# A change to a kernel

A Trainium2 kernel in raw Bass. Each change is traced through the code before it is run; then its result is given, and at the end why.

## The inputs

From the reference program:

~~~python
D_MODEL = 1024
BATCH = 1
SEQ = 128
DEPTH = 2
DEC_BATCH = 1
DEC_SEQ = 512
PAST_LEN = 128
GRID_W = 64
BLOCK = 128
ROPE_BASE = 10000.0
EPS = 1e-6
N_Q_HEADS = 8
N_KV_HEADS = 2
HEAD_DIM = 64
ATT_Q = N_Q_HEADS * HEAD_DIM
ATT_KV = N_KV_HEADS * HEAD_DIM
N_RET_HEADS = 4
RET_DK = 128
RET_DV = 128
RET_W = N_RET_HEADS * RET_DK
N_MLP_GROUPS = 4
MLP_W = 512
MLP_GC = MLP_W // N_MLP_GROUPS
N_BRANCH = 3
IN_COLS = ATT_Q + 2 * ATT_KV + 4 * RET_W + 2 * MLP_W + N_BRANCH * D_MODEL
N_MOD = 6
N_EXPERTS = 16
N_EXPERT_GROUPS = 4
EXPERTS_PER_GROUP = N_EXPERTS // N_EXPERT_GROUPS
TOP_K = 2
EXPERT_FF = 512
MOE_BLOCK = 128
kernel_name = 'hybrid_diffusion_prefix_trunk_step'
~~~

The reference program's inputs, by name, type and shape:

~~~text
x_prompt: float32 [1, 128, 1024]
x_sample: float32 [1, 512, 1024]
cache_k: float32 [1, 2, 128, 2, 64]
cache_v: float32 [1, 2, 128, 2, 64]
state_ret_fwd: float32 [1, 2, 4, 128, 128]
state_ret_bwd: float32 [1, 2, 4, 128, 128]
c: float32 [1, 1024]
c_ctx: float32 [1024]
w_mod: float32 [2, 1024, 6144]
b_mod: float32 [2, 6144]
norm1: float32 [2, 1024]
norm2: float32 [2, 1024]
w_in: float32 [2, 1024, 6912]
q_norm: float32 [2, 64]
k_norm: float32 [2, 64]
ret_decay_fwd: float32 [2, 4]
ret_decay_bwd: float32 [2, 4]
ret_gn: float32 [2, 512]
mlp_norm: float32 [2, 512]
w_spatial: float32 [2, 4, 128, 128]
b_spatial: float32 [2, 4, 128]
w_att_o: float32 [2, 512, 1024]
w_ret_o: float32 [2, 512, 1024]
w_mlp_o: float32 [2, 512, 1024]
w_out: float32 [2, 1024, 1024]
w_router: float32 [1024, 16]
b_router: float32 [16]
w_gate: float32 [2, 16, 1024, 512]
w_up: float32 [2, 16, 1024, 512]
w_down: float32 [2, 16, 512, 1024]
~~~

## The kernel

This version passes the check below. Parts that the changes do not touch are left out, as marked.

~~~python
from contextlib import ExitStack
import numpy as np
import concourse.bass as bass
from concourse import mybir
F32 = mybir.dt.float32
U32 = mybir.dt.uint32
F32R = mybir.dt.float32r
ALU = mybir.AluOpType
ACT = mybir.ActivationFunctionType
AX = mybir.AxisListType
P = 128
D = 1024
KD = D // P
LAYERS = 2
NT = 5
NS = 4
PROMPT = NT - 1
T = NT * P
GRID_W = 64
EPS = 1e-6
HQ, HKV, DH = 8, 2, 64
HR = 4
NMOD = 6
IN_COLS = 6912
C_QR, C_MU, C_GATE = 768, 2816, 3840
NE, NG, EPG = 16, 4, 4
FF = 512
NBLK = 26
NTAB = NBLK + 2
OVER_PAIRS = (NBLK - NE) // 2
HALF = 2048
RAW, HIGH = 8, 5
HALVES = 6 * NE
# ... lines 34 to 40 stand in the diff
STATES = [(0, 0), (0, 1), (0, 2), (1, 3), (1, 2), (1, 1), (0, PROMPT), (1, PROMPT)]
def rope_table(dim):
    rows = NS * P // GRID_W
    r = np.repeat(np.arange(rows, dtype=np.float32), GRID_W)
    c = np.tile(np.arange(GRID_W, dtype=np.float32), rows)
    half = dim // 2
    inv = np.float32(10000.0) ** (-np.arange(0, half, 2, dtype=np.float32) / np.float32(half))
    ar, ac = r[:, None] * inv, c[:, None] * inv
# ... lines 49 to 51 left out
    return both.reshape(NS, P, 2 * dim).transpose(1, 0, 2).reshape(P, -1)
def shape_tables():
    i = np.arange(P, dtype=np.float32)
    row = np.broadcast_to(i, (P, P))
    col = row.T
    persistent = [np.eye(P), (col < row), np.ones((P, P)), rope_table(DH), rope_table(P),
                  np.stack([P - 1 - i, i], 1), np.broadcast_to(np.arange(NE), (P, NE)),
                  np.broadcast_to(np.arange(NE) // EPG, (P, NE)),
                  i[:, None] + P * np.arange(NT)[None, :],
                  np.broadcast_to(P * np.arange(1, NT), (P, NT - 1)),
                  np.broadcast_to(np.arange(NTAB), (P, NTAB)), row]
# ... lines 63 to 68 left out
    def __init__(self, sem, per, before=0):
        self.sem, self.per, self.before = sem, per, before
# ... lines 71 to 74 left out
        self.eng, self.sem, self.n = eng, sem, 0
# ... lines 76 to 80 left out
    def do(self, ins):
        self.mark(ins)
        self.settle()
def trunk(nc, I, O):
    with ExitStack() as ctx:
        def sem(name):
            return ctx.enter_context(nc.semaphore(name))
        def signal(name, per, before=0):
            return Signal(sem(name), per, before)
# ... lines 90 to 117 left out
        ps = ctx.enter_context(nc.psum_tensor("ps", [P, 8, 512], F32))
        def w_(a, n):
            return work[:, a:a + n]
        e_raw = [ring_lo[:, n * HALF:(n + 1) * HALF] for n in range(RAW)]
        slot = [ring_lo[:, s * SLOT:(s + 1) * SLOT] for s in range(4)] + [w_(0, SLOT), w_(SLOT, SLOT)]
# ... lines 123 to 126 left out
        ident = take(const, P)
        before = take(const, P)
# ... lines 129 to 158 left out
        psums = take(small, 40)
        recip = take(small, 40)
        scT = take(small, 16)
        mean_var = take(small, 2 * HR)
        v_cache = take(small, P)
        assert at[0] <= 3900, at[0]
        xr = w_(0, NT * D).rearrange("p (t d) -> p t d", t=NT)
        attT = branch[:, 0:4 * T].rearrange("p (c t) -> p c t", c=4)
# ... lines 167 to 180 left out
        mod_ev = sem("mod_ev")
# ... lines 182 to 187 left out
        MODT = 2 * NMOD
        NGRP = MODT // 4
        mixer = [("q", 0), ("kv", 1), ("qr", 2), ("kr", 0), ("vr", 2), ("mods", 1), ("mods", 2),
                 ("gr", 0), ("mu", 1), ("mv", 3),
                 ("o0", 2), ("g00", 1), ("g01", 0), ("o1", 3), ("g10", 1), ("g11", 0),
                 ("o2", 2), ("g20", 1), ("g21", 0), ("out0", 3), ("out1", 1)]
        high_slot = {"qr": 3, "kr": 1, "vr": 3}
        guest = {1: "kr", 3: "vr"}
# ... lines 196 to 203 stand in the diff
                planned(("mod", l, 4 * g + j), mod_slot[g][j])
        planned_group(0, 0)
        for l in range(LAYERS):
            for name, s in mixer:
                if name == "mods":
                    planned_group(l, s)
                else:
                    planned((l, name), s)
            if l + 1 < LAYERS:
                planned_group(l + 1, 0)
            expert_base[l] = list(uses)
            plan.append(("experts", l))
            uses = [u + OVER_PAIRS for u in uses]
        full = [sem(f"slot{s}_full") for s in range(6)]
# ... lines 218 to 237 left out
        hr_g = signal("h_joined", 2)
        z_p = signal("z_product", 25)
        z_a = signal("z_taken", 25)
        qk_v = signal("qk_ready", NT)
        kv_out = signal("kv_out", 32)
        rr_v = signal("ret_roped", NS)
        qt_p = signal("qk_turned", 6)
        qt_a = signal("qkT_ready", 6)
        s_p = signal("scores", 40)
# ... lines 247 to 257 stand in the diff
        st_a = signal("start_states", 2)
        st_out = signal("state_out", 32)
        rq_p = signal("ret_q_turned", NT)
        rk_p = signal("ret_k_turned", NT)
        rq_v = signal("ret_qT", NT)
        rk_a = signal("ret_kT", NT)
        in_p = signal("inner_product", NT)
        in_v = signal("inner_ready", NT)
# ... lines 266 to 348 left out
        def w(eng, sig, l, n):
            eng.wait_ge(sig.sem, sig.at(l, n))
# ... lines 351 to 353 left out
        def full_at(key):
            return 16 * (use_of[key] + 1)
        def last_read(key):
            if key[0] == "mod":
                return mod_mm, NGRP * key[1] + key[2] // 4 + 1
            l, name = key
            z = {"q": (z_p, 2 * NT - 1), "kv": (z_p, 2 * NT), "qr": (z_p, 3 * NT), "kr": (z_p, 4 * NT),
# ... lines 361 to 369 left out
        @block.sync
        def _(sp):
            def load(s, src, nk, cols):
                sp.dma_start(slot[s][:, 0:nk * cols].rearrange("p (k c) -> p k c", k=nk), src).then_inc(full[s], 16)
            def rows(ap):
                return ap.rearrange("(k p) c -> p k c", p=P)
            def source(key):
# ... lines 377 to 384 stand in the diff
                c0 = {"q": 0, "kv": 512, "qr": C_QR, "kr": C_QR + 512, "vr": C_QR + 1024, "gr": C_QR + 1536,
                      "mu": C_MU, "mv": C_MU + 512}.get(name)
                if c0 is None:
                    c0 = C_GATE + D * int(name[1]) + 512 * int(name[2])
                cols = 256 if name == "kv" else 512
                return rows(I["w_in"][l, :, c0:c0 + cols]), KD, cols
            def expert(l, e, half):
                for i, (nm, nk, cols) in enumerate((("w_gate", KD, FF), ("w_up", KD, FF), ("w_down", 4, D))):
                    src = I[nm][l:l + 1, bass.ds(e, 1)].rearrange("o e (k p) c -> p (o e k) c", p=P)
                    yield 3 * half + i, src, nk, cols
            def read_before(l, n, j, s):
                if s % 3 < 2:
                    w_loop(sp, a_p, a_p.at(l, 2 * (n - 2) + 1 + s % 3) + 4 * j)
                else:
                    w_loop(sp, y_p, y_p.at(l, 2 * (n - 2) + 2) + 4 * j)
            def load_half(l, n):
                kind, e, h = turns[n]
                src = I[f"w_{kind}"][l, e]
                nk = 2 if kind == "down" else 4
                src = src[nk * P * h:nk * P * (h + 1), :]
                sp.dma_start(e_raw[n % RAW], src.rearrange("(p k) c -> p (k c)", k=nk)
                             ).then_inc(half_in[n % RAW].sem, 16)
            held = [None] * 6
            for key in plan:
                if key[0] != "experts":
                    s = slot_of[key]
                    if held[s] is not None:
# ... lines 412 to 419 stand in the diff
                    if n < RAW:
                        sp.wait_ge(*last_read(held[n // 2]))
                    else:
                        w(sp, eh_p, l, n - RAW + 1)
                    load_half(l, n)
                w(sp, eh_p, l, HALVES)
                n_over = sp.value_load(slots_u[0:1, N_OVER:N_OVER + 1], min_val=0, max_val=9)
                with sp.If(n_over > 0):
                    for half in range(2):
                        e = sp.value_load(slots_u[0:1, E_OVER + half:E_OVER + half + 1], min_val=0, max_val=NE - 1)
                        for s, src, nk, cols in expert(l, e, half):
                            load(s, src, nk, cols)
                    with sp.Fori(1, OVER_PAIRS) as j:
                        for half in range(2):
                            e = sp.value_load(slots_u[0:1, bass.ds(2 * j + (E_OVER + half), 1)],
                                              min_val=0, max_val=NE - 1)
                            for s, src, nk, cols in expert(l, e, half):
                                read_before(l, half, j, s)
                                load(s, src, nk, cols)
                with sp.Else():
                    for s in range(6):
                        sp.sem_inc(full[s], 16 * OVER_PAIRS)
                w(sp, y_p, l, 2 * NB2)
                held = [None] * 6
        xn = w_(6144, NT * D).rearrange("p (t d) -> p t d", t=NT)
        sq1 = w_(5120, D)
        zr = w_(0, NT * 3 * 512).rearrange("p (t i c) -> p t i c", t=NT, i=3)
# ... lines 447 to 456 stand in the diff
        kdec = [w_(8704, 512), w_(9216, 512)]
        o_tmp = w_(8704, 512)
        sb_st = [w_(9728 + 512 * n, 512) for n in range(NS)]
        sf_st = [w_(11776 + 512 * n, 512) for n in range(NS)]
        rqT, rqTf, rqTb, rkT = (w_(13824 + 512 * n, 512).rearrange("p (h i) -> p h i", h=HR) for n in range(4))
        inner = [w_(15872 + 512 * b, 512).rearrange("p (h i) -> p h i", h=HR) for b in range(2)]
        sgr = w_(16896, 512)
# ... lines 464 to 470 left out
        gate1 = w_(15232, 2 * D).rearrange("p (s d) -> p s d", s=2)
        xh = hT[:, :].rearrange("p (t d) -> p t d", t=NT)
        out_tmp = w_(13312, 512)
        sq2 = w_(13824, D)
        h2 = w_(0, NT * D).rearrange("p (t d) -> p t d", t=NT)
        shift2 = [w_(5120, D), branch[:, 5120:6144]]
        gain2 = [w_(6144, D), branch[:, 6144:7168]]
        norm2_row = w_(7168, D)
# ... lines 479 to 487 left out
        xb = [w_(8192 + D * b, D) for b in range(2)]
        xbT = [w_(10240 + D * b, D) for b in range(2)]
# ... lines 490 to 492 left out
        yb = [w_(15360 + D * b, D) for b in range(2)]
        y1 = [w_(11264 + 2 * D * b, D) for b in range(2)]
        y2 = [w_(11264 + 2 * D * b + D, D) for b in range(2)]
        gate2 = w_(15360, 2 * D).rearrange("p (s d) -> p s d", s=2)
        exb = [w_(10240 + D * b, D) for b in range(2)]
        ehd = w_(16384, FF)
        eyb = [branch[:, D * b:D * (b + 1)] for b in range(2)]
# ... lines 500 to 523 left out
        def heads(a):
            return a.rearrange("p (h i) -> p h i", h=HR)
        def bank(b, n=512):
            return ps[:, b, 0:n]
        def two(b):
            return ps[:, b:b + 2, :].rearrange("p b c -> p (b c)")[:, 0:T]
# ... lines 530 to 535 left out
        def tok(tt):
            return slice(tt * P, (tt + 1) * P)
        @block.tensor
        def _(pe):
            def mm(out, lhsT, rhs, k, n):
                return pe.matmul(out, lhsT, rhs, start=(k == 0), stop=(k == n - 1))
            def mod_group(l, g, b):
                pe.wait_ge(bias_in[g], 16 * (l + 1))
                for j in range(4):
                    key = ("mod", l, 4 * g + j)
                    pe.wait_ge(full[slot_of[key]], full_at(key))
                for k in range(KD):
                    for j in range(4):
                        wt = slot[slot_of["mod", l, 4 * g + j]]
                        pe.matmul(ps[32 * j:32 * j + 2, b, :], scT[:, k:16:KD], wt[:, k * 512:(k + 1) * 512],
                                  start=(k == 0), stop=False)
                bias = mod_area(l, g)[0]
                for j in range(4):
                    i = pe.matmul(ps[32 * j:32 * j + 2, b, :], ones[32 * j:32 * j + 1, 0:2],
                                  bias[32 * j:32 * j + 1, :], start=False, stop=True)
                i.then_inc(mod_mm, 1)
            pe.wait_ge(cond_in, 16 * 3)
            pe.transpose(ps[:, 7, 0:16], cond_rows, ident[0:16, 0:16]).then_inc(cond_t, 1)
            pe.wait_ge(cond_s, 1)
            mod_group(0, 0, 4)
            for l in range(LAYERS):
                def loaded(name):
                    s = slot_of[l, name]
                    pe.wait_ge(full[s], full_at((l, name)))
# ... lines 565 to 568 left out
                pe.wait_ge(mod_ev, MODT * l + 4)
                w(pe, aux_in, l, aux_in.per)
                w(pe, modr_in, l, 32)
                pe.transpose(ps[:, 4, 0:40], mod_rows, ident[0:40, 0:40]).then_inc(au_p.sem, 1)
# ... lines 573 to 584 left out
                def project(g, name, tt, cols):
# ... lines 586 to 588 left out
                    for k in range(KD):
                        i = mm(bank(4 + g % 4, cols), h3[:, k, tok(tt)], wt[:, k * cols:(k + 1) * cols], k, KD)
# ... lines 591 to 595 left out
                for tt in range(NT):
# ... lines 597 to 599 left out
                    project(2 * tt + 1, "kv", tt, 256)
                    if tt + 2 < NT:
                        turn_in(tt + 2)
                def project_split(s, name, tt):
# ... lines 604 to 607 left out
                    w_hi_z, w_lo_z = slot_r[high_slot[name]], slot_r[slot_of[l, name]]
                    for k in range(KD):
                        h_hi_k = h_high[k // 4][:, (k % 4) * T + tt * P:(k % 4) * T + (tt + 1) * P]
                        h_lo_k = h_lo[:, k * T + tt * P:k * T + (tt + 1) * P]
                        for m, (hk, wk) in enumerate(((h_hi_k, w_hi_z), (h_hi_k, w_lo_z), (h_lo_k, w_hi_z))):
                            i = mm(bank(4 + g % 4), hk, wk[:, k * 512:(k + 1) * 512], 3 * k + m, 3 * KD)
                    i.then_inc(z_p.sem, 1)
                def turn_qk(tt):
                    if tt >= 2:
                        w(pe, qt_a, l, tt - 1)
                    if tt < NT:
                        w(pe, qk_v, l, tt + 1)
                        for i4 in range(4):
                            pe.transpose(ps[:, tt % 2, i4 * P:(i4 + 1) * P], zq[:, tt, i4 * P:(i4 + 1) * P], ident)
                    src = zq[:, tt, 512:640] if tt < NT else kc_raw
                    pe.transpose(ps[:, 2 + tt % 2, 0:P], src, ident).then_inc(qt_p.sem, 1)
                for s, name in enumerate(("qr", "kr")):
                    for tt in range(NT):
                        project_split(s, name, tt)
                for tt in range(NT - 1):
# ... lines 628 to 640 stand in the diff
                    else:
# ... lines 642 to 679 stand in the diff
                for u in range(NU):
                    if u + 1 < NU:
# ... lines 682 to 699 stand in the diff
                        w(pe, kv_v, l, n - 1)
                    for h in range(HR):
                        hs = slice(h * P, (h + 1) * P)
                        i = pe.matmul(ps[:, n % 2, hs], kdec[n % 2][:, hs], zr[:, tt, 2, hs], start=True, stop=True)
                    i.then_inc(kv_p.sem, 1)
                def turn_ret(tt):
                    w(pe, rn_v, l, tt + 1)
                    if tt >= 1:
                        w(pe, rt_ev, l, tt)
# ... lines 709 to 716 stand in the diff
                w(pe, st_a, l, 2)
                for tt in range(NT):
                    for src, b, sig_p, sig_e in ((0, 2, rq_p, rq_v), (1, 3, rk_p, rk_a)):
                        if tt >= 1:
                            w(pe, sig_e, l, tt)
                        for h in range(HR):
                            i = pe.transpose(ps[:, b, h * P:(h + 1) * P], zr[:, tt, src, h * P:(h + 1) * P], ident)
                        i.then_inc(sig_p.sem, 1)
                    if tt >= 1:
                        w(pe, gr_a, l, tt)
                    for k in range(KD):
                        i = mm(bank(5), h3[:, k, tok(tt)], wt[:, k * 512:(k + 1) * 512], k, KD)
# ... lines 729 to 739 left out
                    for h in range(HR):
                        hs = slice(h * P, (h + 1) * P)
                        n = 3 if tt < NS else 1
                        i = mm(ps[:, 6, hs], inner[tt % 2][:, h, :], zr[:, tt, 2, hs], 0, n)
                        if tt < NS:
                            mm(ps[:, 6, hs], rqTf[:, h, :], sf_st[tt][:, hs], 1, n)
                            i = mm(ps[:, 6, hs], rqTb[:, h, :], sb_st[tt][:, hs], 2, n)
# ... lines 747 to 750 left out
                for s, name in enumerate(("mu", "mv")):
                    wt = loaded(name)
                    for tt in range(NT):
# ... lines 754 to 756 left out
                        for k in range(KD):
                            i = mm(bank(g % 4), h3[:, k, tok(tt)], wt[:, k * 512:(k + 1) * 512], k, KD)
# ... lines 759 to 932 left out
                def pair(j, n0, u0):
                    def got(s):
                        pe.wait_ge(full[s], 16 * j + 16 * (expert_base[l][s] + u0 + 1))
# ... lines 936 to 985 left out
        def _(act):
            A = act.activation
# ... lines 988 to 990 left out
            act.dma_start(const[:, :], I["persistent"]).then_inc(cond_in, 16)
# ... lines 992 to 995 left out
            A(scT, ps[:, 7, 0:16], ACT.Silu).then_inc(cond_s, 1)
            step = Steps(act, a_step)
            roots = [0]
            def root(l, ap):
                roots[0] += 1
                act.wait_ge(ms_v.sem, roots[0])
                A(ap, ap, ACT.Sqrt).then_inc(rt_a.sem, 1)
            def take_mods(l, g, b):
                act.wait_ge(mod_mm, l * NGRP + g + 1)
                rows = mod_area(l, g)[1]
                for j in range(4):
                    A(rows[32 * j:32 * j + 2, :], ps[32 * j:32 * j + 2, b, :], ACT.Copy).then_inc(mod_ev, 1)
            def square_in(tt):
                A(sq1, xr[:, tt, :], ACT.Square, accum_out=st[:, tt:tt + 1]).then_inc(ssq1.sem, 1)
# ... lines 1010 to 1016 left out
            for l in range(LAYERS):
# ... lines 1018 to 1024 left out
                def take_z(g):
                    if g < 2 * NT:
                        tt, s = divmod(g, 2)
                        dst, n = (zq[:, tt, 0:512], 512) if s == 0 else (zq[:, tt, 512:768], 256)
                    else:
                        s, tt = divmod(g, NT)
# ... lines 1031 to 1035 left out
                    A(dst, bank(4 + g % 4, n), ACT.Copy, scale=(float(P) ** -0.5 if retention_k else 1.0)
# ... lines 1037 to 1049 left out
                step.do(A(lg, lg, ACT.Exp))
                step.do(A(lg, lg, ACT.Copy, scale=-1.0))
                for f in range(2):
                    for h in range(HR):
                        s_ = lg[:, 4 * f + h:4 * f + h + 1]
                        A(dec_q[:, f, h, :], dist[:, (4 + f) * P:(5 + f) * P], ACT.Exp, scale=s_)
                        A(dec_tmp[:, f, h, :], dist[:, 2 * f * P:(2 * f + 1) * P], ACT.Exp, scale=s_)
                    A(dec_k[:, 4 * f:4 * f + 4], lg[:, 4 * f:4 * f + 4], ACT.Exp, scale=kpos[:, f:f + 1])
                A(dec_chunk, lg, ACT.Exp, scale=float(P)).then_inc(dec_a.sem, 1)
# ... lines 1059 to 1061 left out
                        root(l, st[:, 0:50])
                def take_qk(tt):
                    w(act, qt_p, l, tt + 1)
                    if tt < NT:
                        A(qT[:, :, tok(tt)], heads(bank(tt % 2)), ACT.Copy, scale=float(DH) ** -0.5)
                    k0 = tt * P if tt < NS else (640 if tt == PROMPT else 512)
                    A(kT[:, k0:k0 + P], bank(2 + tt % 2, P), ACT.Copy).then_inc(qt_a.sem, 1)
                for tt in range(NT - 1):
# ... lines 1070 to 1099 stand in the diff
                    w(act, rt_p, l, tt + 1)
                    A(retT[:, :, tok(tt)], heads(bank(7)), ACT.Copy).then_inc(rt_ev.sem, 1)
                for tt in range(NT):
                    w(act, rk_p, l, tt + 1)
                    if tt >= 1:
                        w(act, in_p, l, tt)
                    A(flat(rkT), bank(3), ACT.Copy).then_inc(rk_a.sem, 1)
                    w(act, gr_p, l, tt + 1)
                    if tt >= 1:
                        w(act, rn_v, l, tt)
                    A(sgr, bank(5), ACT.Silu).then_inc(gr_a.sem, 1)
# ... lines 1111 to 1115 left out
                for g in range(2 * NT):
                    w(act, m_p, l, g + 1)
                    A((gu if g < NT else gv)[:, g % NT, :], bank(g % 4), ACT.Gelu_apprx_tanh).then_inc(m_a.sem, 1)
                root(l, st[:, 0:NT])
                act.wait_ge(y_zero, 32)
                for tt in range(NT):
                    w(act, cm_p, l, tt + 1)
                    A(cmT[:, :, tok(tt)], heads(bank(6 + tt % 2)), ACT.Copy).then_inc(cm_a.sem, 1)
                for n in range(24):
# ... lines 1125 to 1127 left out
                    A(in_halves(sg[n % 2]), halves(2 * (n % 2)), ACT.Sigmoid).then_inc(g_a.sem, 1)
                def take_h2(tt):
                    w(act, h2_p, l, tt + 1)
                    A(h2T[:, 0:4, tok(tt)], heads(bank(4 + 2 * (tt % 2))), ACT.Copy).then_inc(h2_a.sem, 1)
                for tt in range(NT):
# ... lines 1133 to 1135 left out
                    A(sq2, xh[:, tt, :], ACT.Square, accum_out=st[:, tt:tt + 1]).then_inc(ssq2.sem, 1)
# ... lines 1137 to 1141 left out
                A(flat(r_sc), bank(0, NT * NE), ACT.Sigmoid).then_inc(sc_a.sem, 1)
                if l + 1 < LAYERS:
                    take_mods(l + 1, 0, 4)
                def pair(j, n0):
                    def take_x(b, n):
                        act.wait_ge(xt_p.sem, xt_p.at(l, n + 1) + 2 * j)
                        A(xbT[b], ps[:, 0:2, :].rearrange("p b c -> p (b c)"), ACT.Copy).then_inc(xt_a.sem, 1)
                    def gate(b):
                        act.wait_ge(a_p.sem, a_p.at(l, 2 * (n0 + b) + 1) + 4 * j)
                        A(sa[b], bank(2 + b), ACT.Silu).then_inc(si_a.sem, 1)
                    def store(b):
                        act.wait_ge(y_out[b].sem, y_out[b].at(l, 16 * (n0 // 2)) + 16 * j)
                        for half in range(2):
                            act.wait_ge(y_p.sem, y_p.at(l, 2 * (n0 + b) + half + 1) + 4 * j)
                            A(yb[b][:, half * 512:half * 512 + 512], bank(2 + b if half else 7),
                              ACT.Copy).then_inc(y_a.sem, 1)
# ... lines 1158 to 1165 left out
                def cast(n):
# ... lines 1167 to 1171 left out
                    A(e_high[n % HIGH], e_raw[n % RAW], ACT.Copy).then_inc(ec_a.sem, 1)
                def rows_high(e):
                    w(act, ex_p, l, e + 1)
                    A(ex_high[e % 2], ps[:, 0:2, :].rearrange("p b c -> p (b c)"), ACT.Copy).then_inc(ex_a.sem, 1)
                def hidden_high(e):
                    w(act, eq_p, l, e + 1)
                    A(eh_high, bank(4), ACT.Copy).then_inc(eq_a.sem, 1)
# ... lines 1179 to 1186 left out
                for n, (kind, e, h) in enumerate(turns):
                    if kind == "gate" and h == 1:
# ... lines 1189 to 1191 left out
                        A(ehd, bank(2), ACT.Silu).then_inc(es_a.sem, 1)
# ... lines 1193 to 1196 left out
                    if kind == "down" and h == 1:
# ... lines 1198 to 1201 left out
                        A(eyb[b], ps[:, 5:7, :].rearrange("p b c -> p (b c)"), ACT.Copy).then_inc(ey_a.sem, 1)
# ... lines 1203 to 1209 left out
                with act.If(n_over > 0):
                    w(act, xt_p, l, 1)
                    A(xbT[0], ps[:, 0:2, :].rearrange("p b c -> p (b c)"), ACT.Copy).then_inc(xt_a.sem, 1)
# ... lines 1213 to 1222 left out
                def weigh(tt):
                    w(act, y1_in[tt % 2], l, 16 * (tt // 2 + 1))
                    A(y1[tt % 2], y1[tt % 2], ACT.Copy, scale=r_wn[0][:, tt:tt + 1]).then_inc(w0_a.sem, 1)
# ... lines 1226 to 1236 left out
        def _(dve):
            V = dve
            TT, TS, STT = V.tensor_tensor, V.tensor_scalar, V.scalar_tensor_tensor
            step = Steps(V, v_step)
            roots = [0]
            def inverse_root(ap, out, inv_n):
                roots[0] += 1
                TS(out=ap, in0=ap, scalar1=inv_n, scalar2=EPS, op0=ALU.mult, op1=ALU.add).then_inc(ms_v.sem, 1)
                V.wait_ge(rt_a.sem, roots[0])
                step.do(V.reciprocal(out, ap))
            def norm_in(l, tt):
                w(V, ssq1, l, tt + 1)
                inverse_root(st[:, tt:tt + 1], st2[:, tt:tt + 1], 1.0 / D)
                TS(out=xn[:, tt, :], in0=xr[:, tt, :], scalar1=st2[:, tt:tt + 1], scalar2=None,
                   op0=ALU.mult).then_inc(xn_v.sem, 1)
# ... lines 1252 to 1254 left out
            for l in range(LAYERS):
# ... lines 1256 to 1261 left out
                STT(out=gains, in0=gains, scalar=1.0, in1=modc[:, 32:40].unsqueeze(1).broadcast_to([P, 2, KD]),
                    op0=ALU.add, op1=ALU.mult).then_inc(mc_v.sem, 1)
# ... lines 1264 to 1282 left out
                def split_z(name):
                    s_ = slot_of[l, name]
                    V.wait_ge(full[s_], full_at((l, name)))
# ... lines 1286 to 1290 left out
                    V.tensor_copy(high, slot[s_]).then_inc(zh_v.sem, 1)
# ... lines 1292 to 1304 left out
                inverse_root(st[:, 0:50], st2[:, 0:50], 1.0 / DH)
                for tt in range(NT):
                    if tt == 3:
                        split_z("vr")
                    t10 = qk_tmp.rearrange("p (h d) -> p h d", d=DH)
                    z10 = zq[:, tt, 0:640].rearrange("p (h d) -> p h d", d=DH)
                    step.do(TT(out=t10, in0=z10, in1=st2[:, tt * 10:tt * 10 + 10].unsqueeze(2).broadcast_to([P, 10, DH]),
                               op=ALU.mult))
                    for half in range(2):
                        zz = zq[:, tt, 0:512].rearrange("p (i a d) -> p i a d", i=4, a=2)[:, :, half, :]
                        step.mark(TT(out=zz, in0=t10[:, 4 * half:4 * half + 4, :],
                                     in1=qk_gain[:, 0:DH].unsqueeze(1).broadcast_to([P, 4, DH]), op=ALU.mult))
                    i = TT(out=z10[:, 8:10, :], in0=t10[:, 8:10, :],
                           in1=qk_gain[:, DH:2 * DH].unsqueeze(1).broadcast_to([P, 2, DH]), op=ALU.mult)
                    if tt == PROMPT:
                        i.then_inc(qk_v.sem, 1)
                        continue
# ... lines 1322 to 1324 left out
                    def rope(src, tmp, table, dim):
                        nh = src.shape[1] // dim
                        for b in range(2):
                            sin = quarter(table[:, tt, 1, :], b, dim // 4).broadcast_to([P, nh, 2, dim // 4])
                            step.mark(TT(out=quarter(tmp, b, dim // 4), in0=quarter(src, 1 - b, dim // 4), in1=sin,
                                         op=ALU.mult))
                        step.settle()
                        hh = src.rearrange("p (h d) -> p h d", d=dim)
                        step.do(TT(out=hh, in0=hh, in1=table[:, tt, 0, :].unsqueeze(1).broadcast_to([P, nh, dim]),
                                   op=ALU.mult))
                        return TT(out=src, in0=src, in1=tmp, op=ALU.add)
                    rope(zq[:, tt, 0:640], qk_tmp, rope_a, DH).then_inc(qk_v.sem, 1)
                    w(V, qk_v, l, tt + 1)
                w(V, dec_a, l, 1)
                w(V, aux_in, l, aux_in.per)
                for f in range(2):
                    mask = dist[:, (2 * f + 1) * P:(2 * f + 2) * P].unsqueeze(1).broadcast_to([P, HR, P])
                    step.mark(TT(out=dec_tmp[:, f], in0=dec_tmp[:, f], in1=mask, op=ALU.mult))
                step.settle()
                TT(out=dec_in, in0=dec_tmp[:, 0], in1=dec_tmp[:, 1], op=ALU.add).then_inc(dec_v.sem, 1)
                w(V, dec_v, l, 1)
                for tt in range(NS):
# ... lines 1347 to 1367 stand in the diff
                    if tt == PROMPT:
                        V.tensor_copy(st_buf[back], bank(n % 2)).then_inc(kv_v.sem, 1)
                        continue
                    old, new = (sb_st[tt], sb_st[tt - 1]) if back else (sf_st[tt], sf_st[tt + 1])
                    step.do(TT(out=heads(st_tmp), in0=heads(old),
                               in1=dec_chunk[:, 4 * back:4 * back + 4].unsqueeze(2).broadcast_to([P, HR, P]),
                               op=ALU.mult))
                    TT(out=new, in0=st_tmp, in1=bank(n % 2), op=ALU.add).then_inc(kv_v.sem, 1)
                    w(V, kv_v, l, n + 1)
                w(V, kv_out, l, 32)
                for tt in range(NT):
                    w(V, rq_p, l, tt + 1)
                    if tt < NS:
                        step.mark(TT(out=rqTf, in0=heads(bank(2)), in1=dec_q[:, 0], op=ALU.mult))
                        step.mark(TT(out=rqTb, in0=heads(bank(2)), in1=dec_q[:, 1], op=ALU.mult))
                    V.tensor_copy(flat(rqT), bank(2)).then_inc(rq_v.sem, 1)
                    w(V, in_p, l, tt + 1)
                    TT(out=inner[tt % 2], in0=heads(bank(4)), in1=dec_in, op=ALU.mult).then_inc(in_v.sem, 1)
# ... lines 1386 to 1394 left out
                    for h in range(HR):
                        hs = slice(h * P, (h + 1) * P)
                        step.mark(TS(out=o_tmp[:, hs], in0=bank(6)[:, hs], scalar1=mean_var[:, 2 * h:2 * h + 1],
                                     scalar2=bna[:, 4 + h:5 + h], op0=ALU.subtract, op1=ALU.mult))
                    step.settle()
                    step.do(TT(out=o_tmp, in0=o_tmp, in1=ret_gain, op=ALU.mult))
                    w(V, gr_a, l, tt + 1)
                    TT(out=o_tmp, in0=o_tmp, in1=sgr, op=ALU.mult).then_inc(rn_v.sem, 1)
                V.tensor_copy(h_hi, hT[:, :]).then_inc(hh_v.sem, 1)
                def split_gate(n):
                    br, c = divmod(n, KD)
                    name = f"g{br}{c // 4}"
                    V.wait_ge(full[slot_of[l, name]], full_at((l, name)))
                    if n >= 3:
                        w(V, g_p, l, n - 2)
                    raw, rest = (m[slot_of[l, name]].rearrange("p (k c) -> p k c", k=KD)[:, :, (c % 4) * P:(c % 4 + 1) * P]
                                 for m in (slot, slot_r))
# ... lines 1412 to 1422 left out
                for tt in range(NT):
                    STT(out=gv[:, tt, :], in0=gv[:, tt, :], scalar=st2[:, tt:tt + 1], in1=mlp_gain, op0=ALU.mult,
                        op1=ALU.mult).then_inc(vn_v.sem, 1)
# ... lines 1426 to 1432 left out
                for n in range(24):
# ... lines 1434 to 1437 left out
                    if n < KD:
                        TT(out=in_halves(mixT[:, c, :]), in0=in_halves(sg[n % 2]), in1=prod, op=ALU.mult).then_inc(mix_v.sem, 1)
# ... lines 1440 to 1464 left out
                def take_h2(tt):
                    w(V, h2_p, l, tt + 1)
                    V.tensor_copy(h2T[:, 4:8, tok(tt)], heads(bank(5 + 2 * (tt % 2)))).then_inc(h2_q.sem, 1)
# ... lines 1468 to 1538 left out
                for n in range(2):
# ... lines 1540 to 1557 left out
                    TT(out=slot_oh[n], in0=iota_s.unsqueeze(1).broadcast_to([P, NT, P]),
                       in1=r_mod[n].unsqueeze(2).broadcast_to([P, NT, P]), op=ALU.is_equal).then_inc(tab_v.sem, 1)
# ... lines 1560 to 1573 left out
                def pair(j, n0):
                    for b in range(2):
                        V.wait_ge(si_a.sem, si_a.at(l, n0 + b + 1) + 2 * j)
                        V.wait_ge(a_p.sem, a_p.at(l, 2 * (n0 + b) + 2) + 4 * j)
                        TT(out=hd[b], in0=sa[b], in1=bank(4 + b), op=ALU.mult).then_inc(hd_v.sem, 1)
# ... lines 1579 to 1596 left out
                for n, (kind, e, h) in enumerate(turns):
                    if kind == "gate" and h == 1 and e >= 1:
                        hidden_low(e - 1)
                    if kind == "up" and h == 1:
# ... lines 1601 to 1604 left out
                        TT(out=ehd, in0=ehd, in1=bank(3), op=ALU.mult).then_inc(ed_v.sem, 1)
# ... lines 1606 to 1632 left out
        def _(pool):
# ... lines 1634 to 1638 left out
            def store_mods(l, g):
                rows = mod_area(l, g)[1]
                for j in range(4):
                    G.wait_ge(mod_ev, l * MODT + 4 * g + j + 1)
                    c = (4 * g + j) * 512
                    G.dma_start(mod_dram[l].rearrange("s m d -> s (m d)")[:, c:c + 512],
                                rows[32 * j:32 * j + 2, :]).then_inc(mod_st, 16)
            def spread(out, ap):
                return G.dma_start(out, ap.partition_broadcast(P))
            def layer_inputs(l):
                G.dma_start(mod_rows[32:40, :], I["norm1"][l].rearrange("(k p) -> k p", p=P)).then_inc(aux_in.sem, 16)
                for out, nm in ((qk_gain[:, 0:DH], "q_norm"), (qk_gain[:, DH:2 * DH], "k_norm"),
                                (ret_gain, "ret_gn"), (mlp_gain, "mlp_norm"), (lg[:, 0:4], "ret_decay_fwd"),
                                (lg[:, 4:8], "ret_decay_bwd")):
                    spread(out, I[nm][l]).then_inc(aux_in.sem, 16)
                G.dma_start(ws_raw.rearrange("p (g j) -> p g j", g=4),
                            I["w_spatial"][l].rearrange("g i j -> i g j")).then_inc(aux_in.sem, 16)
                with nc.allow_non_contiguous_dma(reason="512 numbers, once per layer"):
                    G.dma_start(bs, I["b_spatial"][l].rearrange("g i -> i g")).then_inc(aux_in.sem, 16)
                G.dma_start(kc_raw, I["cache_k"][:, l].rearrange("b t h d -> (b t) (h d)")).then_inc(aux_in.sem, 16)
                G.dma_start(v_cache, I["cache_v"][:, l].rearrange("b t h d -> (b t) (h d)")).then_inc(aux_in.sem, 16)
                for n, nm in enumerate(("state_ret_fwd", "state_ret_bwd")):
                    G.dma_start(heads(s_raw[:, 512 * n:512 * n + 512]),
                                I[nm][:, l].rearrange("b h d e -> d (b h) e")).then_inc(aux_in.sem, 16)
                G.dma_start(dist, I["distances"]).then_inc(aux_in.sem, 16)
# ... lines 1664 to 1669 left out
            G.dma_start(xr[:, 0:NS, :], I["x_sample"].rearrange("o (t p) d -> p (o t) d", p=P)).then_inc(xin, 16)
            G.dma_start(xr[:, PROMPT, :], I["x_prompt"].rearrange("o p d -> (o p) d")).then_inc(xin, 16)
            G.dma_start(w_rt.rearrange("p (k e) -> p k e", k=KD),
                        I["w_router"].rearrange("(k p) e -> p k e", p=P)).then_inc(const_in, 16)
            G.dma_start(b_rt, I["b_router"].partition_broadcast(P)).then_inc(const_in, 16)
# ... lines 1675 to 1678 left out
            for l in range(LAYERS):
# ... lines 1680 to 1693 left out
                for n, nm in enumerate(("new_k", "new_v")):
                    G.dma_start(O[nm][:, l].rearrange("b t h d -> (b t) (h d)"),
                                zq[:, PROMPT, 512 + P * n:640 + P * n]).then_inc(kv_out.sem, 16)
                w(G, z_p, l, 5 * NT)
                for n in range(2):
                    part = slice(4 * T * n, 4 * T * (n + 1))
                    G.tensor_tensor(out=hT[:, part], in0=h_high[n].bitcast(F32), in1=h_lo[:, part].bitcast(F32),
                                    op=ALU.add).then_inc(hr_g.sem, 1)
# ... lines 1702 to 1704 left out
                if l == 0:
                    G.memset(zeros, 0.0).then_inc(zeroed, 1)
                    G.wait_ge(zeroed, 1)
                    for half in range(2):
                        G.dma_start(y_dram[NE * P:NBLK * P, half * 512:half * 512 + 512].rearrange("(b p) d -> p b d", p=P),
                                    zeros.unsqueeze(1).broadcast_to([P, OVER, 512])).then_inc(y_zero, 16)
# ... lines 1711 to 1717 left out
                for n, (back, tt) in enumerate(STATES):
                    if n >= 2:
                        w(G, kv_p, l, n - 1)
                    G.tensor_tensor(out=heads(kdec[n % 2]), in0=heads(zr[:, tt, 1, :]),
                                    in1=dec_k[:, 4 * back:4 * back + 4].unsqueeze(2).broadcast_to([P, HR, P]),
                                    op=ALU.mult).then_inc(kd_g.sem, 1)
                for back, nm in enumerate(("new_sf", "new_sb")):
                    w(G, kv_v, l, 7 + back)
                    G.dma_start(O[nm][:, l].rearrange("b h d e -> d (b h) e"),
                                heads(st_buf[back])).then_inc(st_out.sem, 16)
                w(G, hh_v, l, 1)
                w(G, m_p, l, 2 * NT)
                for n in range(2):
                    part = slice(n * 4 * T, (n + 1) * 4 * T)
# ... lines 1732 to 1742 left out
                spread(norm2_row, I["norm2"][l]).then_inc(mod2_in.sem, 16)
# ... lines 1744 to 1747 left out
                for tt in range(NT):
                    w(G, h2_v, l, tt + 1)
                    G.dma_start(h2_dram[tok(tt), :], h2[:, tt, :]).then_inc(h2_out.sem, 16)
# ... lines 1751 to 1828 left out
def kernel(**inputs):
# ... lines 1830 to 1840 left out
    for key, a in arrays.items():
        ins[key[3:-5]] = nc.dram_tensor(key, a.shape, _mybir.dt.from_np(a.dtype), kind="ExternalInput").ap()
# ... lines 1843 to 1847 left out
~~~

## The check

Each version is built for the chip and then run in the instruction-level simulator with its race detector on. The run must end, and the outputs must be finite and agree with the reference within bounds. A version can fail by a data race, a semaphore race, a deadlock, NaN or inf, wrong values, a read of memory that it has not written, or a refusal by the build. The simulator fills memory that was never written with NaN and refuses most reads of bytes that still belong to an earlier tile.

## Change 1, to the kernel above

~~~diff
--- before.py
+++ after.py
@@ -34,7 +34,7 @@
 SLOT = 4096
 BIG = 1.0e30
 QK_TURNS = ((0,), (1, 2), (3,), (4, 5))
-MOD_TURNS = {2: 1, 4: 2}
+MOD_TURNS = {14: 1, 26: 2}
 DEST, N_OVER, E_OVER = NTAB, NTAB + 2 * NT, NTAB + 2 * NT + 1
 OVER = 2 * OVER_PAIRS
 BLK_IDX = E_OVER + OVER
@@ -196,8 +196,9 @@
         mod_slot = {0: (0, 2, 3, 1), 1: (0, 1, 2, 3), 2: (0, 1, 2, 3)}
         uses, use_of, slot_of, plan, expert_base = [0] * 6, {}, {}, [], {}
         def planned(key, s):
-            use_of[key], slot_of[key] = uses[s], s
-            uses[s] += 1
+            n = 2 if key[1] == "o0" else 1
+            use_of[key], slot_of[key] = uses[s] + n - 1, s
+            uses[s] += n
             plan.append(key)
         def planned_group(l, g):
             for j in range(4):
@@ -247,11 +248,10 @@
         mx_v = signal("max_ready", 40)
         e_a = signal("probs", 40)
         pt_p = signal("probs_turned", 40)
+        nm_v = signal("probs_normed", 40)
         pt_a = signal("probsT_ready", 40)
         pv_p = signal("pv_done", 40)
-        at_v = signal("att_ready", NT)
-        at_p = signal("att_turned", NT)
-        at_a = signal("attT_ready", NT)
+        at_a = signal("attT_ready", 20)
         kd_g = signal("kdec_ready", 8)
         kv_p = signal("kv_product", 8)
         kv_v = signal("state_ready", 8)
@@ -377,8 +377,8 @@
                 if key[0] == "mod":
                     return rows(I["w_mod"][key[1], :, key[2] * 512:(key[2] + 1) * 512]), KD, 512
                 l, name = key
-                if name[0] == "o" and name[1] != "u":
-                    return rows(I[("w_att_o", "w_ret_o", "w_mlp_o")[int(name[1])]][l]), 4, D
+                if name in ("o1", "o2"):
+                    return rows(I["w_ret_o" if name == "o1" else "w_mlp_o"][l]), 4, D
                 if name[:3] == "out":
                     h = int(name[3])
                     return rows(I["w_out"][l, :, 512 * h:512 * h + 512]), KD, 512
@@ -412,8 +412,15 @@
                         sp.wait_ge(*last_read(held[s]))
                     if key[0] == "mod" and key[2] // 4 == 1 and s in guest:
                         sp.wait_ge(*last_read((key[1], guest[s])))
+                    held[s] = key
+                    if key[1] == "o0":
+                        for a in range(2):
+                            part = slice(a * DH, (a + 1) * DH)
+                            sp.dma_start(slot[s][part, :].rearrange("p (i c) -> p i c", i=4),
+                                         I["w_att_o"][key[0], 4 * DH * a:4 * DH * (a + 1), :].rearrange(
+                                             "(i d) c -> d i c", d=DH)).then_inc(full[s], 16)
+                        continue
                     load(s, *source(key))
-                    held[s] = key
                     continue
                 l = key[1]
                 for n in range(HALVES):
@@ -447,10 +454,10 @@
         qT = w_(7680, 4 * T).rearrange("p (i t) -> p i t", i=4)
         kT = w_(10240, 768)
         zq = w_(11264, NT * 768).rearrange("p (t c) -> p t c", t=NT)
-        prob = [w_(15104 + 640 * b, 640) for b in range(2)]
+        prob = [w_(15104 + 640 * a, 640) for a in range(2)]
         dec_tmp = w_(15104, 1024).rearrange("p (f h i) -> p f h i", f=2, h=HR)
         rope_tmp = w_(15104, 1024)
-        probT = [w_(16384 + 640 * b, 640) for b in range(2)]
+        probT = [w_(16384 + 640 * a, 640) for a in range(2)]
         qk_tmp = w_(16384, 640)
         st_tmp = w_(7680, 512)
         st_buf = [w_(7680, 512), w_(8192, 512)]
@@ -628,13 +635,14 @@
                     for t2 in QK_TURNS[tt]:
                         turn_qk(t2)
                     project_split(2, "vr", tt)
+                NU = NT * HQ
                 def score(u):
-                    tt, h = divmod(u, HQ)
-                    half, i4 = divmod(h, 4)
-                    b = 2 * (u % 2)
+                    v, a = divmod(u, 2)
+                    tt, i4 = divmod(v, 4)
+                    b = 2 * a
                     if u >= 2:
                         w(pe, e_a, l, u - 1)
-                    part = slice(half * DH, half * DH + DH)
+                    part = slice(a * DH, a * DH + DH)
                     if tt < NS:
                         pe.matmul(bank(b), qT[part, i4, tok(tt)], kT[part, 0:512], start=True, stop=True)
                         i = pe.matmul(bank(b + 1, P), qT[part, i4, tok(tt)], kT[part, 512:640], start=True, stop=True)
@@ -642,38 +650,33 @@
                         i = pe.matmul(bank(b, P), qT[part, i4, tok(tt)], kT[part, 640:768], start=True, stop=True)
                     i.then_inc(s_p.sem, 1)
                 def turn_probs(u):
-                    w(pe, e_a, l, u + 1)
+                    w(pe, nm_v, l, u + 1)
                     if u >= 1:
                         w(pe, pt_a, l, u)
-                    nk = 5 if u // HQ < NS else 1
-                    for c in range(nk):
+                    for c in range(5 if u // HQ < NS else 1):
                         out = ps[:, 4, c * P:(c + 1) * P] if c < 4 else ps[:, 5, 0:P]
                         i = pe.transpose(out, prob[u % 2][:, c * P:(c + 1) * P], ident)
                     i.then_inc(pt_p.sem, 1)
-                def values(u):
-                    tt, h = divmod(u, HQ)
-                    kv = 640 + DH * (h // 4)
-                    w(pe, pt_a, l, u + 1)
-                    if h == 0 and tt >= 2:
-                        w(pe, at_a, l, tt - 1)
-                    if h == 0 and tt in MOD_TURNS:
-                        pe.wait_ge(mod_ev, MODT * l + 4 + 4 * MOD_TURNS[tt])
+                def values(v):
+                    tt = v // 4
+                    w(pe, pt_a, l, 2 * v + 2)
+                    if v >= 2:
+                        w(pe, at_a, l, v - 1)
+                    if 2 * v in MOD_TURNS:
+                        pe.wait_ge(mod_ev, MODT * l + 4 + 4 * MOD_TURNS[2 * v])
                     nk = 5 if tt < NS else 1
                     for c in range(nk):
-                        if tt == PROMPT:
-                            v = zq[:, PROMPT, kv:kv + DH]
-                        elif c < NS:
-                            v = zq[:, c, kv:kv + DH]
-                        else:
-                            v = v_cache[:, kv - 640:kv - 640 + DH]
-                        i = mm(ps[:, 6 + tt % 2, h * DH:(h + 1) * DH], probT[u % 2][:, c * P:(c + 1) * P], v, c, nk)
-                    i.then_inc(pv_p.sem, 1)
-                def turn_att(tt):
-                    w(pe, at_v, l, tt + 1)
-                    for c in range(4):
-                        i = pe.transpose(ps[:, 6 + tt % 2, c * P:(c + 1) * P], zq[:, tt, c * P:(c + 1) * P], ident)
-                    i.then_inc(at_p.sem, 1)
-                NU = NT * HQ
+                        for a in range(2):
+                            kv = 640 + DH * a
+                            if tt == PROMPT:
+                                val = zq[:, PROMPT, kv:kv + DH]
+                            elif c < NS:
+                                val = zq[:, c, kv:kv + DH]
+                            else:
+                                val = v_cache[:, kv - 640:kv - 640 + DH]
+                            i = mm(ps[a * DH:(a + 1) * DH, 6 + v % 2, 0:P], val, probT[a][:, c * P:(c + 1) * P], c, nk)
+                            if c == nk - 1:
+                                i.then_inc(pv_p.sem, 1)
                 w(pe, qt_a, l, NT + 1)
                 score(0)
                 project_split(2, "vr", NT - 1)
@@ -682,18 +685,14 @@
                         score(u + 1)
                     if u == 0:
                         w(pe, z_a, l, 5 * NT)
+                    if u >= 2 and u % 2 == 0:
+                        values(u // 2 - 1)
                     turn_probs(u)
-                    if u >= 1:
-                        values(u - 1)
-                    if u >= 11 and (u - 11) % HQ == 0:
-                        turn_att((u - 11) // HQ)
-                    if u % HQ == 6 and u // HQ + 1 in MOD_TURNS:
-                        tt = u // HQ + 1
-                        w(pe, at_a, l, tt - 1)
-                        mod_group(l, MOD_TURNS[tt], 6 + tt % 2)
-                values(NU - 1)
-                turn_att(NT - 1)
-                w(pe, e_a, l, NU)
+                    if u in MOD_TURNS:
+                        w(pe, at_a, l, u // 2 - 1)
+                        mod_group(l, MOD_TURNS[u], 6 + (u // 2) % 2)
+                values(NU // 2 - 1)
+                w(pe, pv_p, l, NU)
                 for n, (_, tt) in enumerate(STATES):
                     w(pe, kd_g, l, n + 1)
                     if n >= 2:
@@ -709,8 +708,7 @@
                     for c in range(4):
                         i = pe.transpose(ps[:, 7, c * P:(c + 1) * P], o_tmp[:, c * P:(c + 1) * P], ident)
                     i.then_inc(rt_p.sem, 1)
-                w(pe, pt_a, l, NU)
-                w(pe, at_a, l, NT)
+                w(pe, at_a, l, NU // 2)
                 wt = loaded("gr")
                 w(pe, hr_g, l, 2)
                 w(pe, kv_v, l, 2 * (NS - 1))
@@ -1070,30 +1068,38 @@
                     for t2 in QK_TURNS[tt]:
                         take_qk(t2)
                     take_z(4 * NT + tt)
+                NU = NT * HQ
                 def exp_unit(u):
                     n = 640 if u // HQ < NS else P
                     w(act, mx_v, l, u + 1)
+                    if u >= 2:
+                        w(act, pt_p, l, u - 1)
                     A(prob[u % 2][:, 0:n], two(2 * (u % 2))[:, 0:n], ACT.Exp, bias=negmax[:, u:u + 1],
                       accum_out=psums[:, u:u + 1]).then_inc(e_a.sem, 1)
-                def take_att(tt):
-                    w(act, at_p, l, tt + 1)
-                    w(act, hr_g, l, 2)
-                    A(attT[:, :, tok(tt)], heads(bank(6 + tt % 2)), ACT.Copy).then_inc(at_a.sem, 1)
-                NU = NT * HQ
+                def take_probs(u):
+                    n = 640 if u // HQ < NS else P
+                    w(act, pt_p, l, u + 1)
+                    if u >= 2:
+                        w(act, pv_p, l, 2 * (u // 2))
+                    A(probT[u % 2][:, 0:n], two(4)[:, 0:n], ACT.Copy).then_inc(pt_a.sem, 1)
+                def take_att(v):
+                    w(act, pv_p, l, 2 * v + 2)
+                    if v == 0:
+                        w(act, hr_g, l, 2)
+                    A(attT[:, v % 4, tok(v // 4)], bank(6 + v % 2, P), ACT.Copy).then_inc(at_a.sem, 1)
                 exp_unit(0)
                 take_z(5 * NT - 1)
                 for u in range(NU):
                     if u + 1 < NU:
                         exp_unit(u + 1)
-                    w(act, pt_p, l, u + 1)
-                    n = 640 if u // HQ < NS else P
-                    A(probT[u % 2][:, 0:n], two(4)[:, 0:n], ACT.Copy).then_inc(pt_a.sem, 1)
-                    if u >= 12 and (u - 12) % HQ == 0:
-                        take_att((u - 12) // HQ)
-                    if u % HQ == 7 and u // HQ + 1 in MOD_TURNS:
-                        tt = u // HQ + 1
-                        take_mods(l, MOD_TURNS[tt], 6 + tt % 2)
-                take_att(NT - 1)
+                    take_probs(u)
+                    if u == 5:
+                        take_att(0)
+                    if u >= 5 and u % 2 == 1:
+                        take_att((u - 3) // 2)
+                    if u - 1 in MOD_TURNS:
+                        take_mods(l, MOD_TURNS[u - 1], 6 + ((u - 1) // 2) % 2)
+                take_att(NU // 2 - 1)
                 A(sf_st[0], s_raw[:, 0:512], ACT.Copy).then_inc(st_a.sem, 1)
                 A(sb_st[NS - 1], s_raw[:, 512:1024], ACT.Copy).then_inc(st_a.sem, 1)
                 def take_ret(tt):
@@ -1347,21 +1353,23 @@
                     w(V, z_a, l, 3 * NT + tt + 1)
                     rope(zr[:, tt, 0:2, :].rearrange("p i c -> p (i c)"), rope_tmp, rope_r, P).then_inc(rr_v.sem, 1)
                     w(V, rr_v, l, tt + 1)
-                def att_out(tt):
-                    w(V, pv_p, l, HQ * (tt + 1))
-                    step.do(V.reciprocal(recip[:, HQ * tt:HQ * tt + HQ], psums[:, HQ * tt:HQ * tt + HQ]))
-                    TT(out=zq[:, tt, 0:512].rearrange("p (h d) -> p h d", d=DH),
-                       in0=bank(6 + tt % 2).rearrange("p (h d) -> p h d", d=DH),
-                       in1=recip[:, HQ * tt:HQ * tt + HQ].unsqueeze(2).broadcast_to([P, HQ, DH]),
-                       op=ALU.mult).then_inc(at_v.sem, 1)
-                for u in range(NT * HQ):
+                def row_max(u):
+                    n = 640 if u // HQ < NS else P
                     w(V, s_p, l, u + 1)
-                    n = 640 if u // HQ < NS else P
                     V.tensor_reduce(negmax[:, u:u + 1], two(2 * (u % 2))[:, 0:n], AX.X, ALU.max,
                                     negate=True).then_inc(mx_v.sem, 1)
-                    if u >= 9 and (u - 9) % HQ == 0:
-                        att_out((u - 9) // HQ)
-                att_out(NT - 1)
+                def norm_probs(u):
+                    n = 640 if u // HQ < NS else P
+                    w(V, e_a, l, u + 1)
+                    step.do(V.reciprocal(recip[:, u:u + 1], psums[:, u:u + 1]))
+                    TS(out=prob[u % 2][:, 0:n], in0=prob[u % 2][:, 0:n], scalar1=recip[:, u:u + 1], scalar2=None,
+                       op0=ALU.mult).then_inc(nm_v.sem, 1)
+                NU = NT * HQ
+                row_max(0)
+                for u in range(NU):
+                    if u + 1 < NU:
+                        row_max(u + 1)
+                    norm_probs(u)
                 w(V, st_a, l, 2)
                 for n, (back, tt) in enumerate(STATES):
                     w(V, kv_p, l, n + 1)
~~~

### Trace

1. Hunks in order.
- `MOD_TURNS` is keyed by unit instead of token tile: {14: 1, 26: 2}.
- `planned`: `o0` takes two counts on `full[2]`.
- Signals: `nm_v` (40) is new, `at_v` and `at_p` go, `at_a` becomes 20 per layer.
- `source`: the `o0` case goes. SP now issues two 64-partition DMAs into slot 2, and `held[s] = key` moves up.
- `prob` and `probT`: only the index name changes.
- PE: unit u = 2v + a, scores in banks 0-3, transposes in 4-5, values to `ps[a*DH:(a+1)*DH, 6+v%2, 0:P]`; `turn_att` goes; the closing waits change.
- ACT: `exp_unit` gains a wait on `pt_p`; `take_probs`, a new `take_att(v)` and `take_mods` are placed anew.
- DVE: `att_out` goes; `row_max` and `norm_probs` (reciprocal, then in-place scale) come.

2. Slot counts. `use_of = uses[s] + n - 1` gives `full_at` = 16·(uses+2) for `o0`, and the two DMAs add 16 each. Can one DMA's share meet the wait while the other is in flight? The wait asks for the whole 32 above the previous total, so no partial sum satisfies it. The Trainium skill's DMA page warns about two DMAs sharing a semaphore: the danger is a wait below the full total. The preceding user of slot 2 is a mod weight, whose wait is over before `last_read` releases the slot. `expert_base[l] = list(uses)` is taken after the extra count, so experts stay aligned. For mod keys `key[1]` is an integer and never equals "o0". Closed.

3. Weight layout. The DMA puts row (4a+i)·64+d of `w_att_o` at partition 64a+d, chunk i. 4 chunks × 1024 = 4096 = SLOT, and all 128 partitions are written. What does `attT` hold? DVE stored q head 4·half+i at `[i, a=half]` of `zq`, so `qT[64a+d, i4]` is head 4a+i4. `values` writes head 4a+i4 to partitions 64a.., and `take_att` copies to `attT[:, v % 4, tok(v // 4)]`. Chunk i of `attT` therefore meets chunk i of the weights. K and V use kv head a (`part`, `kv = 640 + DH * a`), the head's own group. The numbers agree.

4. The values matmul. `val` is [128, 64], `probT[a]` chunk is [128, 128], output [64, 128] at partition 0 or 64: a legal column tile. Two accumulation groups are open in one bank at once; does the second `start` clear the first? By the Trainium skill's PSUM page, clearing is by bank × written quadrants. a=0 covers quadrants 0-1, a=1 covers 2-3, so they are independent. Both have K=128, so no two row tiles share the bank. In `score`, a=0 (rows 0-63) always writes banks 0-1 and a=1 always banks 2-3, so different row tiles never meet in a bank either.

5. Score and softmax loop by hand.
- u=0: PE score(0), vr projection, score(1), `z_a` 5·NT=25, then turn_probs(0) waiting `nm_v` 1. DVE: row_max(0), row_max(1) (needs score(1), already issued), norm(0) on `e_a` 1. ACT: exp(0), take_z(24), exp(1), take_probs(0). No cycle.
- u=6: PE score(7) needs `e_a` 6; values(2) needs `pt_a` 6 and `at_a` 1; turn_probs(6) needs `nm_v` 7, `pt_a` 6. ACT's trip 5 does exp(6) (`mx_v` 7, `pt_p` 5), take_probs(5) (`pt_p` 6, `pv_p` 4), take_att(0), take_att(1) (`pv_p` 4). values(1) was issued at PE's trip 4 and turn_probs(5) at trip 5, so all are met.
- u=39: no next score; turn_probs(39); then values(19) needs `pt_a` 40 and `at_a` 18. ACT's trip 37 does take_att(17) → 18. The last take_att(19) needs `pv_p` 40. Take_att runs 0, 1, then 2..18 at u=7..39, then 19: 20 increments, matching per=20. `pv_p` gets two per v: 40.

6. Buffer reuse. `prob[u%2]`: exp(u) waits `pt_p` u-1, the end of turn_probs(u-2), and DVE's in-place scale comes after `e_a` u+1, so it inherits that order. PE transposes after `nm_v` u+1. `probT[u%2]`: take_probs(u) waits `pv_p` 2·(u//2), the end of values(u//2-1), its last reader. Banks 4-5: turn_probs(u) waits `pt_a` u. Banks 0-3: score(u) waits `e_a` u-1, that is exp(u-2), itself after row_max(u-2). Banks 6/7: values(v) waits `at_a` v-1, that is take_att(v-2). First use of 6 and 7 follows `z_a` 25. `recip` is settled by `step.do` before TS reads it, so the same-engine read-after-write hazard is covered.

7. Mod groups. At u=14 PE waits `at_a` 6 (take_att(5) emptied bank 7; it runs in ACT trip 13) and writes bank 6+7%2=7. values(6), issued in the same trip, used bank 6. ACT takes it at u=15 from bank 7. values(7) at PE trip 16 waits `mod_ev` MODT·l+8. Could ACT trip 15 need something behind that wait? It needs score(16), turn_probs(15) and values(6), all issued earlier. At u=26: `at_a` 12, bank 7, ACT u=27, values(13) waits `mod_ev` +12. Same shape, closed. SP's group-2 loads depend on `mod_mm` of group 1, reached at u=14.

8. ACT now meets `w(act, hr_g, l, 2)` at u=5 instead of 12. Pool's join waits on `z_p` 5·NT, issued by PE before the loop. Any Pool dependency on mod groups 1 or 2 ahead of it would already have blocked at 12, before the old u=15. No new cycle appears.

9. Removed waits. `e_a` NU before kv products: PE has passed `nm_v` 40, which DVE raises after `e_a` 40. `pt_a` NU: values(19) waited for 40. Bank 7 for `turn_ret` and 6 for outputs: `at_a` 20. The self wait on `pv_p` 40 follows all increments and cannot hang.

10. Overlays after the loop. `sf_st[0]` (11776-12288) covers V of tile 0; ACT writes it after `pv_p` 40. `st_tmp` at 7680 covers qT; DVE writes it after `st_a` 2. `rkT` (15360-15872) covers prob[0]; ACT has seen `pt_p` 40. `inner[0]` (15872) covers prob[1]; DVE's write follows `in_p`, behind all PE reads. Pool's `kdec` at 8704 covers qT; its guarding wait is in omitted lines, which cannot be tested here. The removed signals cannot be used there, but an old count on `at_a` could be.

11. Prompt units u≥32: n=128, nk=1, one transpose, start and stop on c=0, both increments at c=0. `take_att` reads 128 columns on all partitions, all written by the two halves. No unwritten read.

12. Weighing. No fault is certain in the printed lines. The riskiest new access is two interleaved groups in one bank with `probT` reused behind them; the quadrant split and `w(act, pv_p, l, 2 * (u // 2))` close it. The residue is an unseen Pool guard. The forecast is that the version passes.

Verdict before the run: it passes the check (chance of passing: 86 in 100).

### Result

The version passed the check. It also gave the right result on a Trainium2 chip.

## Why change 1 passed

A near version deadlocked:

~~~text
DeadlockException: Deadlock detected!
simulate(): machine quiescent with 17 timeline(s) still parked — deadlock:
  core 0 I-107: parked on SemWait { wait: SyncWait { sync_type: semaphore, id: 104, ant_name: Some("mod_mm"), wait_mode: sem_ge_imm, wait_value: Some(2), wait_reg: None }, receive_overhead_ns: 0 }
  core 0 I-11614: parked on SemWait { wait: SyncWait { sync_type: semaphore, id: 149, ant_name: Some("max_ready"), wait_mode: sem_ge_imm, wait_value: Some(17), wait_reg: None }, receive_overhead_ns: 4 }
[cut]
~~~

From that version to this one:

~~~diff
--- before.py
+++ after.py
@@ -1094,10 +1094,11 @@
                         exp_unit(u + 1)
                     take_probs(u)
+                    if u == 5:
+                        take_att(0)
                     if u >= 5 and u % 2 == 1:
-                        take_att((u - 5) // 2)
+                        take_att((u - 3) // 2)
                     if u - 1 in MOD_TURNS:
                         take_mods(l, MOD_TURNS[u - 1], 6 + ((u - 1) // 2) % 2)
-                for v in range(NU // 2 - 2, NU // 2):
-                    take_att(v)
+                take_att(NU // 2 - 1)
                 A(sf_st[0], s_raw[:, 0:512], ACT.Copy).then_inc(st_a.sem, 1)
                 A(sb_st[NS - 1], s_raw[:, 512:1024], ACT.Copy).then_inc(st_a.sem, 1)
~~~

The place where the change could most easily have broken is the meeting of PE and ACT around the first mod group. At `u` = 14 PE waits `w(pe, at_a, l, u // 2 - 1)`, that is `at_a` 6, before `mod_group`. ACT must have done `take_att(5)` by then. `take_att((u - 3) // 2)` at `u` = 13 does it, with `take_att(0)` and `take_att(1)` both at `u` = 5. Its input, `pv_p` 12, comes from `values(5)`, which PE issues at trip 12. At `u` = 26 the wait is for 12, met by `take_att(11)` at ACT's trip 25.

The near version ran `take_att((u - 5) // 2)`, so trip 13 did only `take_att(4)` and `at_a` stood at 5. The sixth came at trip 15, after `exp_unit(16)`. That call waits for `mx_v` 17, hence for `score(16)`, which PE issues at trip 15, behind its blocked wait. The message shows `max_ready` 17 parked, which matches this call. The wait on `mod_mm` 2 is for group 1 of layer 0, which PE never reached; its owner is likely SP's `last_read`. PE's own parked wait is in the cut part.

The rule comes from the code: an engine runs its waits in program order, so the increment another engine needs must stand before any wait that depends on work which that engine issues behind its own blocked wait.

The trace in hindsight. The forecast was right. Step 7 decided it: it matched `at_a` 6 at PE's `u` = 14 with `take_att(5)` in ACT's trip 13, the exact count by which the near version missed. Step 5 counted the twenty `take_att` calls correctly. The ranking in step 12 put the interleaved groups in one bank first and left out the thin slack of step 7: with the loop's takes only in odd trips, one `take_att` fewer by trip 13 deadlocks. Step 8's remark on Pool and step 10's on `kdec` rested on left-out lines. The pass settles both for the simulator, and the chip run gave the right result.

To carry over. When a per-tile handshake is recut into finer units, list for each wait placed in the middle of a loop the trip in which the other engine makes that increment, and check that no wait standing before it on that engine, in that trip or an earlier one, needs work behind the first wait.
